# A change to a kernel

A Trainium2 kernel in Tile. Each change is traced through the code before it is run; then its result is given, and at the end why.

## The inputs

From the reference program:

~~~python
D_MODEL = 1024
BATCH = 1
SEQ = 512
DEPTH = 2
DEC_BATCH = 8
DEC_SEQ = 1
PAST_LEN = 1024
PAGE_SIZE = 128
D_FF = 2816
CONV_CH = D_MODEL // 2
CONV_A_WIDTH = 31
LRU_CH = D_MODEL // 2
LRU_BLOCKS = 8
LRU_BLOCK = LRU_CH // LRU_BLOCKS
CONV_B_WIDTH = 4
LRU_C = 8.0
ATT_HEADS = 8
ATT_HD = 64
ATT_VD = 2 * ATT_HD
N_MEM = 256
XATT_HEADS = 4
XATT_HD = D_MODEL // XATT_HEADS
Q_BLOCK = 128
N_EVEN = (DEPTH + 1) // 2
N_ODD = DEPTH // 2
EPS = 1e-6
NEG_INF = -1e30
kernel_name = 'hybrid_conformer_rglru_diffattn_step'
~~~

The reference program's inputs, by name, type and shape:

~~~text
x_prompt: float32 [1, 512, 1024]
x_sample: float32 [8, 1, 1024]
state_conv_a: float32 [1, 8, 30, 512]
state_conv_b: float32 [1, 8, 3, 512]
state_lru: float32 [1, 8, 512]
cache_k: float32 [1, 80, 128, 8, 128]
cache_v: float32 [1, 80, 128, 8, 128]
cache_mem_k: float32 [2, 8, 256, 4, 256]
cache_mem_v: float32 [2, 8, 256, 4, 256]
page_table: int32 [8, 8]
mem_prompt: float32 [1, 256, 1024]
ffn1_g: float32 [2, 1024]
ffn1_w_in: float32 [2, 1024, 5632]
ffn1_w_out: float32 [2, 2816, 1024]
mix_g: float32 [2, 1024]
even_w_in: float32 [1, 1024, 2048]
conv_a_w: float32 [1, 31, 512]
conv_a_b: float32 [1, 512]
conv_a_ln_g: float32 [1, 512]
conv_a_ln_b: float32 [1, 512]
conv_b_w: float32 [1, 4, 512]
conv_b_b: float32 [1, 512]
lru_w_a: float32 [1, 8, 64, 64]
lru_b_a: float32 [1, 512]
lru_w_x: float32 [1, 8, 64, 64]
lru_b_x: float32 [1, 512]
lru_lambda: float32 [1, 512]
even_w_out: float32 [1, 1024, 1024]
attn_w_in: float32 [1, 1024, 3072]
lam_q1: float32 [1, 64]
lam_k1: float32 [1, 64]
lam_q2: float32 [1, 64]
lam_k2: float32 [1, 64]
attn_subln_g: float32 [1, 128]
attn_w_out: float32 [1, 1024, 1024]
xattn_g: float32 [2, 1024]
xattn_w_q: float32 [2, 1024, 1024]
xattn_w_kv: float32 [2, 1024, 2048]
xattn_w_out: float32 [2, 1024, 1024]
ffn2_g: float32 [2, 1024]
ffn2_w_in: float32 [2, 1024, 5632]
ffn2_w_out: float32 [2, 2816, 1024]
final_g: float32 [1024]
~~~

## The kernel

This version passes the check below. Parts that the changes do not touch are left out, as marked.

~~~python
import math
from contextlib import ExitStack
import concourse.bass as bass
import concourse.tile as tile
from concourse import mybir
from concourse.masks import make_identity
F32 = mybir.dt.float32
R32 = mybir.dt.float32r
BF16 = mybir.dt.bfloat16
I32 = mybir.dt.int32
AF = mybir.ActivationFunctionType
OP = mybir.AluOpType
AX = mybir.AxisListType
P = 128
D = 1024
KT = 8
T = 512
NS = 8
TT = T + NS
FF = 2816
FT = FF // P
# ... lines 22 to 24 left out
WB = 2
# ... lines 26 to 41 left out
def f32(ap):
    return ap.bitcast(F32)
def halves(ap, n):
    return ap.rearrange("p (s n) -> p s n", s=2, n=n)
class Weights:
    def __init__(self, nc, raw_pool, split_pool, plan, ahead_raw=4, ahead_split=2):
        self.nc, self.raw_pool, self.split_pool, self.plan = nc, raw_pool, split_pool, plan
        self.ahead_raw, self.ahead_split = ahead_raw, ahead_split
        self.raw, self.parts = {}, {}
        self.n_raw = self.n_split = self.at = 0
    def _load(self, i):
        src, nk = self.plan[i][1:3]
        t = self.raw_pool.tile([P, KT, P], F32, name="wraw", tag="wraw")
        self.nc.sync.dma_start(t[:, :nk, :], src)
        self.raw[i] = t
    def _split(self, i):
        nk, whole = self.plan[i][2:]
        raw = self.raw.pop(i)
        if whole:
            self.parts[i] = raw
            return
        hi = self.split_pool.tile([P, KT, P], R32, name="whi", tag="whi")
        lo = self.split_pool.tile([P, KT, P], R32, name="wlo", tag="wlo")
        self.nc.scalar.copy(hi[:, :nk], raw[:, :nk])
        self.nc.vector.tensor_sub(lo[:, :nk], raw[:, :nk], f32(hi[:, :nk]))
        self.parts[i] = (hi, lo)
    def load(self):
        while self.n_raw < min(len(self.plan), self.at + 1 + self.ahead_raw):
            self._load(self.n_raw)
            self.n_raw += 1
    def prime(self, ahead=None):
        self.load()
# ... lines 74 to 82 stand in the diff
class Background:
    def __init__(self):
        self.gens, self.rate, self.budget, self.busy = [], 0.0, 0.0, False
    def add(self, gen):
        self.gens.append(gen)
    def step(self):
        self.busy = True
        c = None
        while self.gens and c is None:
            try:
                c = next(self.gens[0])
            except StopIteration:
                self.gens.pop(0)
        self.busy = False
        return c
    def tick(self, us):
        if self.busy:
            return
        if not self.gens:
            self.budget = 0.0
            return
        self.budget += us * self.rate
        while self.budget > 0:
            c = self.step()
            if c is None:
                self.budget = 0.0
                return
            self.budget -= c
    def drain(self):
        while self.step() is not None:
            pass
class Filler:
    def __init__(self):
        self.gens, self.credit = [], 0.0
    def add(self, gen):
        self.gens.append(gen)
    def one(self):
        while self.gens:
            try:
                return next(self.gens[0])
            except StopIteration:
                self.gens.pop(0)
        return None
    def fill(self, us):
        self.credit += us
        while self.credit > 0:
            c = self.one()
            if c is None:
# ... lines 131 to 133 left out
    def until(self, cond):
        while not cond():
            assert self.one() is not None
    def all(self):
        while self.one() is not None:
            pass
def build(tc, a, outs):
    nc = tc.nc
    (o_yp, o_ys, o_pca, o_pcb, o_plru, o_pk, o_pv, o_pmk, o_pmv,
     o_sca, o_scb, o_slru, o_sk, o_sv) = outs
    ctx = ExitStack()
    V, S, G, PE = nc.vector, nc.scalar, nc.gpsimd, nc.tensor
    bg = Background()
    cst = ctx.enter_context(tc.tile_pool(name="cst", bufs=1))
    res = ctx.enter_context(tc.tile_pool(name="res", bufs=1))
    acts = ctx.enter_context(tc.tile_pool(name="acts", bufs=AB))
    wrawp = ctx.enter_context(tc.tile_pool(name="wrawp", bufs=4))
    wspl = ctx.enter_context(tc.tile_pool(name="wspl", bufs=WB))
    psp = ctx.enter_context(tc.tile_pool(name="psp", bufs=4, space=bass.MemoryType.PSUM))
    drp = ctx.enter_context(tc.tile_pool(name="drp", bufs=1, space=bass.MemoryType.DRAM))
    tmp = ctx.enter_context(tc.tile_pool(name="tmp", bufs=TB))
    def ps():
        return psp.tile([P, 2, 512], F32, name="ps", tag="ps")
    def t2(name="t2"):
        return tmp.tile([P, TT], F32, name=name, tag="t2")
    plan = []
    def wsrc(w, r0, nk, c0):
        return w[r0:r0 + nk * P, c0:c0 + P].rearrange("(k p) c -> p k c", p=P)
    def unit(key, w, r0, nk, c0, whole=False):
# ... lines 163 to 180 stand in the diff
    for i in range(8, 16):
        unit(("z", i), a["even_w_in"][0], 0, KT, i * P)
    plan_sq("kv0", a["xattn_w_kv"][0], 16, whole=True)
    plan_sq("mo0", a["even_w_out"][0], 2)
    plan_sq("kv1", a["xattn_w_kv"][1], KV1_EARLY, whole=True)
# ... lines 186 to 193 stand in the diff
    for h in range(KT):
        unit(("ak", h), a["attn_w_in"][0], 0, KT, D + h * P)
        unit(("av", h), a["attn_w_in"][0], 0, KT, 2 * D + h * P)
        for o in kv1_of.get(h, ()):
            unit(("kv1", o), a["xattn_w_kv"][1], 0, KT, o * P, True)
    plan_sq("mo1", a["attn_w_out"][0])
    plan_sq("xq1", a["xattn_w_q"][1])
    plan_sq("xo1", a["xattn_w_out"][1])
    plan_ffn("f2_1", a["ffn2_w_in"][1], a["ffn2_w_out"][1], CHUNKS_LAST)
    ws = Weights(nc, wrawp, wspl, plan)
# ... lines 204 to 209 left out
    xT = [res.tile([P, TT], F32, name=f"x{k}") for k in range(KT)]
# ... lines 211 to 214 left out
    def gcol(which, l, k):
        base = {"ffn1": 0, "mix": 16, "xattn": 32, "ffn2": 48, "final": 64}[which]
        c = base + l * 8 + k
        return gains[:, c:c + 1]
    caB = prmB[:, 0:4]
    lnG = prmB[:, 4:8]
    lnB = prmB[:, 8:12]
    cbB = prmB[:, 12:16]
    lbA = prmB[:, 16:20]
    lbX = prmB[:, 20:24]
    lamT = prmB[:, 24:28]
# ... lines 226 to 239 stand in the diff
                if len(self.act) == k:
                    self.act.append((acts.tile([P, TT], R32, name="ah", tag="ah"),
                                     acts.tile([P, TT], R32, name="al", tag="al")))
                ah, al = self.act[k]
                g = gcol(self.which, self.l, k)
                S.activation(ah[:, c0:c1], x, AF.Copy, scale=g)
                V.scalar_tensor_tensor(al[:, c0:c1], x, g, f32(ah[:, c0:c1]), op0=OP.mult, op1=OP.subtract)
        def square(self, k, c0=0, c1=TT):
            x = xT[k][:, c0:c1]
            if k == 0:
                S.activation(self.ss[:, c0:c1], x, AF.Square)
            else:
                sq = t2("sq")
                S.activation(sq[:, c0:c1], x, AF.Square)
                V.tensor_add(self.ss[:, c0:c1], self.ss[:, c0:c1], sq[:, c0:c1])
        def rstd(self, c0=0, c1=TT):
            if (c0, c1) not in self.done and (0, TT) not in self.done:
                todo = [r for r in ((0, T), (T, TT)) if r not in self.done and c0 <= r[0] and r[1] <= c1]
                if len(todo) == 2:
                    todo = [(0, TT)]
                for r in todo:
                    self._finish(*r)
                    self.done.add(r)
                self.done.add((c0, c1))
            return self._rstd[:, c0:c1]
        def _finish(self, c0, c1):
            n = (c1 - c0) // 2
            p = ps()
            for s in range(2):
                PE.matmul(p[:, s, :n], ones, self.ss[:, c0 + s * n:c0 + (s + 1) * n], start=True, stop=True)
            sd = t2("sd")
            S.activation(halves(sd[:, c0:c1], n), p[:, :, :n], AF.Sqrt, bias=eps_t, scale=1.0 / D)
            V.reciprocal(self._rstd[:, c0:c1], sd[:, c0:c1])
    H2 = TT // 2
    def mmq(p, hl, act, j, n, first, last):
        hi, lo = hl
        ah, al = act
        for m, (w, x) in enumerate(((hi, ah), (hi, al), (lo, ah))):
            for s in range(2):
                PE.matmul(p[:, s, :n], w[:, j, :], x[:, s * n:(s + 1) * n],
                          start=first and m == 0, stop=last and m == 2)
        us = 6 * n / 2340.0
        bg.tick(us)
        return us
    def mm3(p, hl, act, n, ks=None):
        ks = list(range(len(act)) if ks is None else ks)
        for j, k in enumerate(ks):
            mmq(p, hl, act[k], k, n, j == 0, j == len(ks) - 1)
    def mm3_gen(p, hl, act, n):
        for k in range(len(act)):
            yield mmq(p, hl, act[k], k, n, k == 0, k == len(act) - 1)
    def new_pair():
        return (acts.tile([P, TT], R32, name="ah", tag="ah"), acts.tile([P, TT], R32, name="al", tag="al"))
    def split(src, c0=0, c1=TT):
        hi, lo = new_pair()
        S.copy(hi[:, c0:c1], src[:, c0:c1])
        V.tensor_sub(lo[:, c0:c1], src[:, c0:c1], f32(hi[:, c0:c1]))
        return hi, lo
    split_act = []
    def split_psum(p, n):
        hi, lo = new_pair()
        split_act.append(S.copy(halves(hi[:, :2 * n], n), p[:, :, :n]))
        V.tensor_sub(halves(lo[:, :2 * n], n), p[:, :, :n], halves(f32(hi[:, :2 * n]), n))
        return hi, lo
    def scaled(p, rstd, name, out=None):
        n = rstd.shape[-1] // 2
# ... lines 306 to 311 stand in the diff
            cols = T if lag and ci < LAG else TT
            n = cols // 2
            if lag and ci == LAG:
                lag()
            hs = []
            for f in range(f0, f0 + nf):
                pg = ps()
                mm3(pg, ws.next((tag, "g", f)), act, n)
                pu = ps()
                mm3(pu, ws.next((tag, "u", f)), act, n)
                g = scaled(pg, nrm.rstd(0, cols), "g")
                S.activation(g[:, :cols], g[:, :cols], AF.Silu)
                u = scaled(pu, nrm.rstd(0, cols), "u")
                V.tensor_mul(u[:, :cols], g[:, :cols], u[:, :cols])
                hs.append(split(u, 0, cols))
            last = ci == len(chunks) - 1
            for o in range(KT):
                p = ps()
                mm3(p, ws.next((tag, "o", f0, o)), hs, n)
                x = halves(xT[o][:, :cols], n)
                V.scalar_tensor_tensor(x, p[:, :, :n], 0.5, x, op0=OP.mult, op1=OP.add)
                if last:
                    post(o)
    def to_rows(srcs, dst):
        for c, s in enumerate(srcs):
            n = s.shape[-1]
            PE.transpose(dst[:n, c // 4, (c % 4) * P:(c % 4 + 1) * P], s, ident)
    def row_scale(nrm, out, mult):
        r = nrm.rstd(0, TT) if (0, TT) in nrm.done else nrm.rstd(0, T)
# ... lines 341 to 343 left out
        V.tensor_scalar(out, p[:, 0, :].rearrange("p (t c) -> p t c", t=4)[:, :, 0], mult, None, op0=OP.mult)
# ... lines 345 to 347 left out
    def mem_kv(l, memT, pool, units):
        pend = None
        def finish(o, kv, p):
# ... lines 351 to 353 left out
            S.copy(kvt, p[:, 1, :256].rearrange("p (t c) -> p t c", t=2))
            c = (o % 8) * P
            if o < 8:
                nc.sync.dma_start(scrK[l][o * P:(o + 1) * P, :], kv)
                dst = o_pmk[l, 0].rearrange("t h d -> t (h d)")
            else:
                nc.sync.dma_start(scrV[l].rearrange("(t p) d -> p t d", p=P)[:, :, c:c + P], kvt)
                dst = o_pmv[l, 0].rearrange("t h d -> t (h d)")
            nc.sync.dma_start(dst.rearrange("(t p) d -> p t d", p=P)[:, :, c:c + P], kvt)
        for o in units:
            p = ps()
            w = ws.next((f"kv{l}", o))
            for k in range(KT):
                PE.matmul(p[:, 0, :256], w[:, k, :], memT[:, k, :], start=k == 0, stop=k == KT - 1)
                bg.tick(0.43)
                if k == 2 and pend:
                    finish(*pend)
                    pend = None
                yield 0.43
            kv = pool.tile([P, 256], F32, name="kv", tag="kv", bufs=1)
            S.copy(kv, p[:, 0, :256])
# ... lines 375 to 381 stand in the diff
            S.dma_start(rg[16 * n:16 * n + r], src.rearrange("(r c) -> r c", c=P))
        xin = []
        for tb in range(4):
            xi = sp.tile([P, D], F32, name=f"xin{tb}")
            nc.sync.dma_start(xi, a["x_prompt"][0, tb * P:(tb + 1) * P, :])
            xin.append(xi)
        xis = sp.tile([NS, D], F32, name="xis")
        S.dma_start(xis, a["x_sample"][:, 0, :])
        ws.load()
        pg = ps()
        PE.transpose(pg[:, 0, :72], rg, ident[:72, :72])
        for k in range(KT):
            PE.transpose(pg[:, 1, k * NS:(k + 1) * NS], xis[:, k * P:(k + 1) * P], ident[:NS, :NS])
        V.tensor_copy(gains, pg[:, 0, :72])
        for k in range(KT):
            S.copy(xT[k][:, T:], pg[:, 1, k * NS:(k + 1) * NS])
        n0 = Norm("ffn1", 0)
        px = [ps() for _ in range(4)]
        for tb in range(4):
            for k in range(KT):
                PE.transpose(px[k // 2][:, k % 2, tb * P:(tb + 1) * P], xin[tb][:, k * P:(k + 1) * P], ident)
        ws.prime(0)
        for k in range(KT):
            e = (V.tensor_copy if k // 2 % 2 == 0 else S.copy)(xT[k][:, :T], px[k // 2][:, k % 2, :])
            n0.parts(k)
        with tc.issue_after(e.ins):
# ... lines 408 to 423 stand in the diff
            pg = ps()
            PE.transpose(pg[:, 0, :45], rb, ident[:45, :45])
            PE.transpose(pg[:, 0, 64:188], rc, ident[:124, :124])
            PE.transpose(pg[:, 0, 192:224], rh, ident[:32, :32])
            V.tensor_copy(prmB, pg[:, 0, :45])
            V.tensor_copy(cw.rearrange("p t i -> p (t i)"), pg[:, 0, 64:188])
            V.tensor_copy(h0T.rearrange("p b i -> p (b i)"), pg[:, 0, 192:224])
            yield 0.1
# ... lines 432 to 438 stand in the diff
        def big(tag):
            return acts.tile([P, TT], F32, name="big" + tag, tag=tag)
        with tc.tile_pool(name="mix0", bufs=1) as mp:
            us = mp.tile([P, 4, NS, W_A], F32, name="us")
            rs = mp.tile([P, 4, NS, 4], F32, name="rs")
            ue = mp.tile([P, 4, 30 + T], F32, name="ue")
            re = mp.tile([P, 4, 3 + T], F32, name="re")
# ... lines 446 to 452 left out
            for nm in ("lru_w_a", "lru_w_x"):
# ... lines 454 to 458 left out
                gh = mp.tile([P, 4, P], R32, name=nm + "h")
                gl = mp.tile([P, 4, P], R32, name=nm + "l")
                S.copy(gh, gw)
                V.tensor_sub(gl, gw, f32(gh))
                gws.append((gh, gl))
# ... lines 464 to 467 left out
            def prep():
                for i in range(4):
                    p = ps()
                    for q in range(2):
                        PE.transpose(p[:, 0, q * 120:(q + 1) * 120], hist[:, q, i * P:(i + 1) * P], ident[:120, :120])
                    V.tensor_copy(us[:, i, :, 0:30], p[:, 0, :240].rearrange("p (b t) -> p b t", t=30))
                    yield 0.4
                p = ps()
                for i in range(4):
                    PE.transpose(p[:, 0, i * 24:(i + 1) * 24], histb[:, i * P:(i + 1) * P], ident[:24, :24])
                V.tensor_copy(rs[:, :, :, 0:3], p[:, 0, :96].rearrange("p (i b t) -> p i b t", i=4, t=3))
                yield 0.4
                for kk in range(0, KT, 2):
                    p = ps()
                    for j in range(2):
                        for tb in range(2):
                            PE.transpose(p[:, j, tb * P:(tb + 1) * P], mem[:, tb, (kk + j) * P:(kk + j + 1) * P], ident)
                    S.copy(memT[:, kk:kk + 2, :], p[:, :, :256])
                    yield 0.7
            memT = mp.tile([P, KT, 256], F32, name="memT")
            acc, mix = [big("ah") for _ in range(4)], [None] * 8
            prod = mp.tile([P, NS, W_A], F32, name="prod")
            def conv(ii):
                for i in ii:
                    S.activation(acc[i][:, :T], ue[:, i, 0:T], AF.Identity, scale=cw[:, 0, i:i + 1],
                                 bias=caB[:, i:i + 1])
                for t in range(1, W_A):
                    for i in ii:
                        V.scalar_tensor_tensor(acc[i][:, :T], ue[:, i, t:t + T], cw[:, t, i:i + 1], acc[i][:, :T],
                                               op0=OP.mult, op1=OP.add)
                        yield 0.6
                for i in ii:
                    V.tensor_mul(prod, us[:, i], cw[:, None, :, i].to_broadcast([P, NS, W_A]))
                    V.reduce_sum(acc[i][:, T:], prod, axis=AX.X)
                    V.tensor_scalar(acc[i][:, T:], acc[i][:, T:], caB[:, i:i + 1], None, op0=OP.add)
                    yield 0.9
            bg.rate = 0.4
            bg.add(prep())
            for i in range(4):
                pv = ps()
                mm3(pv, ws.next(("z", i)), act, H2)
                val = scaled(pv, nrm.rstd(), "val")
                pgt = ps()
                mm3(pgt, ws.next(("z", 4 + i)), act, H2)
                gt = scaled(pgt, nrm.rstd(), "gt")
# ... lines 513 to 515 left out
                if i == 1:
                    bg.add(conv((0, 1)))
            bg.rate = R_M
            for i in range(4):
                p = ps()
                mm3(p, ws.next(("z", 8 + i)), act, H2)
                t = scaled(p, nrm.rstd(), "br")
                S.copy(re[:, i, 3:], t[:, :T])
                S.copy(rs[:, i, :, 3], t[:, T:])
            ch = mp.tile([P, 4], F32, name="ch")
            cc = mp.tile([P, 4], F32, name="cc")
            def decay():
                sm = mp.tile([P, 5, 4], F32, name="sm")
                e_, z_, z2_, ac, rl = (sm[:, j, :] for j in range(5))
                V.tensor_scalar(rl, lamT, -1.0, 0.0, op0=OP.mult, op1=OP.max)
                V.scalar_tensor_tensor(e_, lamT, -1.0, lamT, op0=OP.mult, op1=OP.min)
                S.activation(e_, e_, AF.Exp)
                V.tensor_scalar(z_, e_, 2.0, None, op0=OP.add)
# ... lines 534 to 537 left out
                for m in (15, 13, 11, 9, 7, 5, 3, 1):
                    V.tensor_mul(ac, ac, z2_)
                    V.tensor_scalar(ac, ac, 1.0 / m, None, op0=OP.add)
                    yield 0.3
                V.tensor_mul(ac, ac, z_)
                V.scalar_tensor_tensor(rl, ac, 2.0, rl, op0=OP.mult, op1=OP.add)
                V.tensor_scalar(ch, rl, 4.0, None, op0=OP.mult)
                V.tensor_scalar(cc, rl, -8.0, None, op0=OP.mult)
                yield 0.3
            ge = [big("ah") for _ in range(4)]
            hl = mp.tile([P, 4, 1 + NS], F32, name="hl")
            def lru():
                yield from decay()
                xr = [big("al") for _ in range(4)]
                gr = [big("ah") for _ in range(4)]
                gi = [big("al") for _ in range(4)]
                for i in range(4):
                    S.activation(xr[i][:, :T], re[:, i, 0:T], AF.Identity, scale=cbW[:, i:i + 1], bias=cbB[:, i:i + 1])
                    V.tensor_scalar(xr[i][:, T:], rs[:, i, :, 0], cbW[:, i:i + 1], cbB[:, i:i + 1],
                                    op0=OP.mult, op1=OP.add)
                for i0 in (0, 2):
# ... lines 559 to 566 left out
                    for i in (i0, i0 + 1):
                        xh, xl = split(xr[i])
# ... lines 569 to 600 left out
            def norm_a():
                def channel_mean(src):
                    s1 = t2("cm")
# ... lines 604 to 644 left out
            bg.drain()
# ... lines 646 to 653 left out
            bg.drain()
# ... lines 655 to 696 left out
    class Pages:
        def __init__(self, pool, bufs):
            self.slots, self.k, self.loads, self.t = [(pool, bufs)] * bufs, 0, [], {}
            self.n = self.at = 0
# ... lines 701 to 704 left out
        def add(self, loads):
# ... lines 706 to 708 left out
        def next(self):
            while self.n < min(len(self.loads), self.at + len(self.slots)):
                pool, bufs = self.slots[self.k]
                self.k = (self.k + 1) % len(self.slots)
                t = pool.tile([P, D], F32, name="page", tag="pg", bufs=bufs)
                self.loads[self.n](t)
                self.t[self.n] = t
                self.n += 1
            t = self.t.pop(self.at)
            self.at += 1
            return t
# ... lines 720 to 729 left out
        for o, (_, nk) in enumerate(units):
# ... lines 731 to 794 left out
    def xattn_sample(l, qs, pool, dst, pages):
        qd = rows_to_dram(qs, pool, f"qxd{l}")
        yield 1.0
        sc = pool.tile([P, 2, 32], F32, name="xsc", tag="xsc", bufs=1)
# ... lines 799 to 849 left out
    class XHead:
        def __init__(self, l, pool, h, q, rs16):
            self.l, self.pool, self.h, self.q, self.rs16 = l, pool, h, q, rs16
            kr = pool.tile([P, 2, 256], F32, name="kvr", tag="kvr", bufs=2)
            nc.sync.dma_start(kr, scrK[l].rearrange("(f p) t -> p f t", p=P)[:, 2 * h:2 * h + 2, :])
            self.kp = pool.tile([P, 2, 2, 256], R32, name="kvs", tag="kvs", bufs=4)
            S.copy(self.kp[:, 0], kr)
            V.tensor_sub(self.kp[:, 1], kr, f32(self.kp[:, 0]))
            vr = pool.tile([P, 2, 256], F32, name="kvr", tag="kvr", bufs=2)
            nc.sync.dma_start(vr, scrV[l].rearrange("(t p) d -> p t d", p=P)[:, :, h * 256:(h + 1) * 256])
            self.vp = pool.tile([P, 2, 2, 256], R32, name="kvs", tag="kvs", bufs=4)
            S.copy(self.vp[:, 0], vr)
            V.tensor_sub(self.vp[:, 1], vr, f32(self.vp[:, 0]))
        def scores(self):
            p = ps()
            for qb in range(4):
                dst = p[:, qb // 2, (qb % 2) * 256:(qb % 2 + 1) * 256]
# ... lines 867 to 877 left out
            for qb in range(4):
                S.activation(pr[:, qb, :], pv[:, qb, :], AF.Exp, bias=st[:, 1, qb:qb + 1],
                             scale=self.rs16[:, qb:qb + 1], accum_out=st[:, 2, qb:qb + 1])
            V.reciprocal(st[:, 3], st[:, 2])
            for qb in range(4):
                V.tensor_scalar(pr[:, qb, :], pr[:, qb, :], st[:, 3, qb:qb + 1], None, op0=OP.mult)
            bg.tick(2.6)
        def weights(self):
# ... lines 886 to 889 left out
            self.wh = self.pool.tile([P, 2, T], R32, name="wTh", tag="wTh", bufs=1)
            self.wl = self.pool.tile([P, 2, T], R32, name="wTl", tag="wTl", bufs=1)
            S.copy(self.wh, pt)
            V.tensor_sub(self.wl, pt, f32(self.wh))
            bg.tick(0.9)
        def values(self):
# ... lines 896 to 904 left out
            for dt in range(2):
                hi, lo = new_pair()
                S.copy(hi[:, :T], po[:, dt, :])
                V.tensor_sub(lo[:, :T], po[:, dt, :], f32(hi[:, :T]))
                out.append((hi, lo))
            bg.tick(2.6)
            return out
    class OutProj:
        def __init__(self, tag, O, post):
            self.tag, self.O, self.post, self.early = tag, O, post, []
        def start(self):
            self.early = [(ps(), ws.next((self.tag, o))) for o in range(2)]
            for k in range(KT):
                for o in range(2):
                    while len(self.O) <= k:
# ... lines 920 to 922 left out
        def finish(self):
            for o in range(KT):
                if o < 2:
                    p = self.early[o][0]
                else:
                    p = ps()
                    mm3(p, ws.next((self.tag, o)), self.O, 256)
                x = halves(xT[o][:, :T], 256)
                V.tensor_add(x, p[:, :, :256], x)
                self.post(o, 0, T)
    def xattn(l, nrm, nnext, pool, cols, on_q, extra, first):
        act, n = nrm.act, cols // 2
# ... lines 935 to 937 left out
        def proj(h):
            pair = []
            for f in (2 * h, 2 * h + 1):
                p = ps()
                yield from mm3_gen(p, ws.next((f"xq{l}", f)), act, n)
                if f == 0:
                    nrm.rstd(0, cols)
                pair.append(split_psum(p, n))
                on_q(f, p)
            q[h] = pair
        for h in range(4):
            if h < first:
                for _ in proj(h):
                    pass
            else:
                fl.add(proj(h))
        O = []
        op = OutProj(f"xo{l}", O, nnext.tile_)
        extra(fl)
        fl.add(op.start())
        fl.fill(2.7)
        row_scale(nrm, rs16, 1.0 / 16)
        heads = []
        for h in range(5):
            if h < 4:
                fl.until(lambda: h in q)
                heads.append(XHead(l, pool, h, q.pop(h), rs16))
# ... lines 965 to 973 left out
    def xattn0(nrm, nnext):
        with tc.tile_pool(name="xa0", bufs=2) as pool:
            qs = pool.tile([P, KT, NS], F32, name="qs", tag="qs", bufs=1)
            os_ = pad32(pool, "pad")
            def on_q(f, p):
                V.tensor_mul(qs[:, f, :], p[:, 1, H2 - NS:H2], nrm.rstd()[:, T:])
            pages = Pages(pool, PGB0)
            wo = sq_units(a["xattn_w_out"][0])
            pages.add(mem_loads(0) + unit_loads(wo))
            def chain():
                yield from xattn_sample(0, qs, pool, os_, pages)
                p = yield from small_linear(os_, wo, pool, pages)
                for k in range(KT):
                    V.tensor_add(xT[k][:, T:], xT[k][:, T:], p[:, k, :])
                    nnext.tile_(k, T, TT)
                yield 1.0
            def extra(fl):
                def g():
                    bg.add(chain())
                    yield 0.0
                fl.add(g())
            bg.rate = R_X0
            xattn(0, nrm, nnext, pool, TT, on_q, extra, XF0)
            bg.drain()
# ... lines 998 to 1005 stand in the diff
    comb = cst.tile([64, 32], F32, name="comb")
    V.tensor_add(comb, ident[:64, 0:32], ident[:64, 32:64])
    ind = cst.tile([P, 2], F32, name="ind")
    V.memset(ind, 0.0)
    for m in range(2):
        V.memset(ind[64 * m:64 * m + 64, m:m + 1], 1.0)
    idx = cst.tile([P, 64], I32, name="idx")
    lamc = cst.tile([P, 4], F32, name="lamc")
    gsub = cst.tile([P, 1], F32, name="gsub")
    V.tensor_scalar(gsub, sublnG, 1.0 - LAM_INIT, None, op0=OP.mult)
    with tc.tile_pool(name="l1c", bufs=1) as lp:
        jp = lp.tile([P, P], F32, name="jp")
        G.iota(jp, pattern=[[1, P]], base=0, channel_multiplier=-1, allow_small_or_imprecise_dtypes=True)
        V.tensor_scalar(maskb, jp, 0.0, NEG, op0=OP.is_gt, op1=OP.mult)
# ... lines 1020 to 1022 left out
        G.dma_start(pti, a["page_table"].rearrange("b j -> (b j)")[None, :].to_broadcast([P, 64]))
        ptf = lp.tile([P, 64], F32, name="ptf")
        V.tensor_copy(ptf, pti)
        V.tensor_scalar(idx, ptf, 128.0, pr_, op0=OP.mult, op1=OP.add)
        lq = lp.tile([P, 4, 64], F32, name="lq")
        for j, nm in enumerate(("lam_q1", "lam_k1", "lam_q2", "lam_k2")):
            G.dma_start(lq[:, j, :], a[nm].to_broadcast([P, 64]))
        for j in range(2):
            V.tensor_mul(lq[:, 2 * j, :], lq[:, 2 * j, :], lq[:, 2 * j + 1, :])
            V.reduce_sum(lamc[:, j:j + 1], lq[:, 2 * j, :], axis=AX.X)
        S.activation(lamc[:, 0:2], lamc[:, 0:2], AF.Exp)
        V.tensor_sub(lamc[:, 2:3], lamc[:, 1:2], lamc[:, 0:1])
        V.tensor_scalar(lamc[:, 2:3], lamc[:, 2:3], -LAM_INIT, None, op0=OP.add)
        V.memset(lamc[0:32, 3:4], 1.0)
# ... lines 1037 to 1044 stand in the diff
        kc = a["cache_k"][0].rearrange("n p h d -> (n p) (h d)")
        vc = a["cache_v"][0].rearrange("n p h d -> (n p) (h d)")
        def pload(src, b, j):
            def f(t):
                G.indirect_dma_start(out=t, out_offset=None, in_=src,
                                     in_offset=bass.IndirectOffsetOnAxis(ap=idx[:, b * 8 + j:b * 8 + j + 1], axis=0))
            return f
        att = pool.tile([P, KT, NS], F32, name="atts", tag="atts", bufs=1)
        pn = pool.tile([P, KT, NS], F32, name="pn", tag="pn", bufs=1)
        order = []
        for g in range(2):
            bj = [(b, j) for b in range(4 * g, 4 * g + 4) for j in range(8)]
            order.append(bj)
        seq = [("k", 0)] * 32 + [("k", 1)] * K1
        nk, nv = 32 - K1, 32
        while nk or nv:
            if nk:
                seq.append(("k", 1))
                nk -= 1
            for _ in range(V_PER_K):
                if nv:
                    seq.append(("v", 0))
                    nv -= 1
        seq += [("v", 1)] * 32
        its = {(c, g): iter(order[g]) for c in "kv" for g in range(2)}
        pages.add([pload(kc if x[0] == "k" else vc, *next(its[x])) for x in seq])
        page_order()
        w_all = [None, None]
        def k_steps(g):
            sc = pool.tile([P, 8, 64], F32, name="sc", tag="sc", bufs=2)
            def reduce(b, j, pr):
                V.reduce_sum(sc[:, j, :].rearrange("p (m h b) -> p h m b", m=2, h=8)[:, :, :, b % 4],
                             pr.rearrange("p (h m d) -> p h m d", h=8, m=2), axis=AX.X)
            for b, j in order[g]:
                if j == 0:
                    bq = pool.tile([P, D], F32, name="bq", tag="bq")
                    G.dma_start(bq, qd[b:b + 1, :].to_broadcast([P, D]))
                kt = pages.next()
# ... lines 1083 to 1087 left out
            w_all[g] = sc
        def softmax(g):
            sc = w_all[g]
            p = ps()
            for j in range(8):
                PE.transpose(p[:64, j // 4, (j % 4) * P:(j % 4 + 1) * P], sc[:, j, :], ident)
# ... lines 1094 to 1105 left out
            V.tensor_scalar(nm_, mx, -0.125, None, op0=OP.mult)
            yield 1.6 * C_T
            pm = pool.tile([64, 2, 512], F32, name="pm", tag="pr", bufs=PRB)
            S.activation(pm, p[:64], AF.Exp, bias=nm_, scale=0.125, accum_out=l_)
            S.activation(pnew, snew, AF.Exp, bias=nm_, scale=0.125)
# ... lines 1111 to 1114 left out
            V.tensor_scalar(pm, pm, r_, None, op0=OP.mult)
# ... lines 1116 to 1120 left out
            PE.matmul(p[:, 1, 0:32], pnew.to_broadcast([64, P]), comb, start=True, stop=True)
# ... lines 1122 to 1124 left out
            S.copy(w[:, :8], pv[:, :, :32])
            S.copy(w[:, 8], p[:, 1, 0:32])
# ... lines 1127 to 1129 left out
        def v_steps(g):
# ... lines 1131 to 1134 left out
            for b, j in order[g]:
                jj = b % 4
                vt = pages.next()
                for h in range(8):
                    c = 32 * (h % 4)
                    PE.matmul(p[c:c + 1, h // 4, jj * P:(jj + 1) * P],
                              w[:, j, h * 4 + jj:h * 4 + jj + 1], vt[:, h * P:(h + 1) * P],
                              start=(j == 0 and jj == 0), stop=(j == 7), skip_group_check=True,
# ... lines 1143 to 1149 left out
        held = 0.0
        for x in seq:
            if x == ("v", 0) and count[x] == 0:
                while not ready():
                    yield 0.5
                yield from softmax(0)
                yield next(steps[x])
            if x == ("v", 1) and count[x] == 0:
                yield from softmax(1)
                yield next(steps[x])
            c = next(steps[x])
# ... lines 1161 to 1182 left out
    def layer1(nrm, nx, nf, sp):
# ... lines 1184 to 1209 left out
        for f0, nf_ in CHUNKS_LAST[:LAG]:
# ... lines 1211 to 1229 left out
        with tc.tile_pool(name="at1", bufs=2) as pool:
# ... lines 1231 to 1294 left out
            O = []
# ... lines 1296 to 1299 left out
            wt, state = {}, {}
            def blks(t, qb):
                return t[:, qb:3 * min(qb, 2) + qb + 1:3, :]
            def A(h, qb):
# ... lines 1304 to 1328 left out
            def B(h, qb):
                if qb == 0:
                    for part in "hl":
                        wt[part] = pool.tile([P, 10, P], R32, name="wt" + part, tag="wt" + part, bufs=1)
# ... lines 1333 to 1344 left out
            def C(h):
# ... lines 1346 to 1355 left out
            def E(h):
# ... lines 1357 to 1361 left out
                hi, lo = new_pair()
# ... lines 1363 to 1390 left out
        with tc.tile_pool(name="xa1", bufs=2) as pool, tc.tile_pool(name="pgx", bufs=2) as px:
# ... lines 1392 to 1395 left out
        def lag():
            bg.drain()
# ... lines 1398 to 1423 left out
    nf = Norm("ffn2", 1)
    nl = Norm("final", 0, hilo=False)
    with ExitStack() as ctx2:
        sp = ctx2.enter_context(tc.tile_pool(name="smp", bufs=2))
        lag, pages = layer1(nmix, nx, nf, sp)
        pages.more(ctx2.enter_context(tc.tile_pool(name="late", bufs=2)), PGL)
        bg.rate = R_F
        calls = []
        xg = []
        def post(o):
            if not calls:
                bg.drain()
                calls.append(1)
            xg.append(acts.tile([P, TT], F32, name="xg", tag="ah"))
            if o < KT - 1:
                nl.tile_(o)
                e = S.activation(xg[o], xT[o], AF.Copy, scale=gcol("final", 0, o))
                if o == 1:
                    with tc.issue_after(e.ins):
                        S.preload_act_table_set("sqrt_and_others")
            else:
                V.tensor_scalar(xg[o], xT[o], gcol("final", 0, o), None, op0=OP.mult)
        ffn("f2_1", nf, post, CHUNKS_LAST, lag)
    with tc.tile_pool(name="fin", bufs=2) as pool:
# ... lines 1448 to 1453 left out
        def sums(src, first):
# ... lines 1455 to 1493 left out
def kernel(**inputs):
# ... lines 1495 to 1503 left out
    outs = [nc.dram_tensor(f"out_{i}_dram", shape, mybir.dt.from_np(_np.dtype(dtype)), kind="ExternalOutput").ap()
# ... lines 1505 to 1509 left out
    return tuple(g.reshape(s).astype(d, copy=False) for g, (s, d) in zip(got, _OUTS))
~~~

## The check

Each version is built for the chip and then run in the instruction-level simulator with its race detector on. The run must end, and the outputs must be finite and agree with the reference within bounds. A version can fail by a data race, a semaphore race, a deadlock, NaN or inf, wrong values, a read of memory that it has not written, or a refusal by the build. The simulator fills memory that was never written with NaN and refuses most reads of bytes that still belong to an earlier tile. Tile gives a tile its slot at its first write; tiles of one tag take their slots in the order in which the code first writes them, while other ready work may be reordered; a deadlock over slots is found when the kernel is built. The race detector takes semaphore waits and drains, with what follows from them, as order. Queue order serves between TensorE's matmuls and transposes, except in the row-tile case below; on another engine it does not order a compute instruction's write after an earlier compute instruction's read, whatever the distance. It also counts as data races, when nothing orders them, two engines on one PSUM bank and 32-partition quadrant, reads included; two matmuls from different row tiles of one tiling mode into one bank and quadrant; and two Pool instructions in which different Q7 cores both read or both write the same 16 partitions, the cores being counted from each operand's start partition. A wait on an engine's compute instruction covers its earlier compute instructions. Most reads of SBUF or PSUM bytes last written under another tensor's name are refused, padding included.

## Change 1, to the kernel above

~~~diff
--- before.py
+++ after.py
@@ -74,9 +74,9 @@
         while self.n_split < min(len(self.plan), self.at + 1 + (self.ahead_split if ahead is None else ahead)):
             self._split(self.n_split)
             self.n_split += 1
-    def next(self, key):
+    def next(self, key, ahead=None):
         assert self.plan[self.at][0] == key, (self.plan[self.at][0], key)
-        self.prime()
+        self.prime(ahead)
         hl = self.parts.pop(self.at)
         self.at += 1
         return hl
@@ -163,18 +163,20 @@
         plan.append((key, wsrc(w, r0, nk, c0), nk, whole))
     CHUNKS = [(0, 8), (8, 8), (16, 6)]
     CHUNKS_LAST = [(16, 6), (0, 8), (8, 8)]
+    PLAIN = {"f1_0": (0, 1, 8, 16), "f2_0": (0, 1, 8, 16), "f1_1": (0, 8, 16)}
     LAG = 2
-    def plan_ffn(tag, win, wout, chunks=CHUNKS):
+    def plan_ffn(tag, win, wout, chunks=CHUNKS, plain=None):
         for f0, nf in chunks:
             for f in range(f0, f0 + nf):
-                unit((tag, "g", f), win, 0, KT, f * P)
-                unit((tag, "u", f), win, 0, KT, FF + f * P)
+                whole = plain is not None and f not in plain
+                unit((tag, "g", f), win, 0, KT, f * P, whole)
+                unit((tag, "u", f), win, 0, KT, FF + f * P, whole)
             for o in range(KT):
                 unit((tag, "o", f0, o), wout, f0 * P, nf, o * P)
     def plan_sq(tag, w, n=KT, o0=0, whole=False):
         for o in range(o0, n):
             unit((tag, o), w, 0, KT, o * P, whole)
-    plan_ffn("f1_0", a["ffn1_w_in"][0], a["ffn1_w_out"][0])
+    plan_ffn("f1_0", a["ffn1_w_in"][0], a["ffn1_w_out"][0], plain=PLAIN["f1_0"])
     for i in range(4):
         unit(("z", i), a["even_w_in"][0], 0, KT, i * P)
         unit(("z", 4 + i), a["even_w_in"][0], 0, KT, (4 + i) * P)
@@ -186,8 +188,8 @@
     plan_sq("mo0", a["even_w_out"][0], KT, 2)
     plan_sq("xq0", a["xattn_w_q"][0])
     plan_sq("xo0", a["xattn_w_out"][0])
-    plan_ffn("f2_0", a["ffn2_w_in"][0], a["ffn2_w_out"][0])
-    plan_ffn("f1_1", a["ffn1_w_in"][1], a["ffn1_w_out"][1])
+    plan_ffn("f2_0", a["ffn2_w_in"][0], a["ffn2_w_out"][0], plain=PLAIN["f2_0"])
+    plan_ffn("f1_1", a["ffn1_w_in"][1], a["ffn1_w_out"][1], plain=PLAIN["f1_1"])
     plan_sq("aq", a["attn_w_in"][0])
     kv1_of = {h: range(KV1_EARLY + (16 - KV1_EARLY) * (h - 1) // 7, KV1_EARLY + (16 - KV1_EARLY) * h // 7)
               for h in range(1, KT)}
@@ -226,14 +228,16 @@
     cbW = prmB[:, 28:44]
     sublnG = prmB[:, 44:45]
     class Norm:
-        def __init__(self, which, l, hilo=True):
-            self.which, self.l, self.hilo = which, l, hilo
+        def __init__(self, which, l, hilo=True, seven=None):
+            self.which, self.l, self.hilo, self.seven = which, l, hilo, seven
             self.act, self.done = [], set()
             self.ss = res.tile([P, TT], F32, name="ssum", tag="ssum", bufs=1)
             self._rstd = res.tile([P, TT], F32, name="rstd", tag="rstd", bufs=1)
         def tile_(self, k, c0=0, c1=TT):
             self.parts(k, c0, c1)
             self.square(k, c0, c1)
+            if self.seven and k % 2:
+                self.seven.operands(self, k // 2)
         def parts(self, k, c0=0, c1=TT):
             x = xT[k][:, c0:c1]
             if self.hilo:
@@ -306,6 +310,158 @@
         t = t2(name) if out is None else out
         V.tensor_mul(halves(t[:, :2 * n], n), p[:, :, :n], halves(rstd, n))
         return t
+    class Seven:
+        def __init__(self, pool):
+            self.pool = pool
+            self.T = {}
+        def operands(self, nrm, j):
+            e, o = xT[2 * j], xT[2 * j + 1]
+            ge, go = (gcol(nrm.which, nrm.l, k) for k in (2 * j, 2 * j + 1))
+            sc = self.pool.tile([P, 5, H2], F32, name="tsc", tag="tsc")
+            xo = t2("xo")
+            S.activation(sc[:, 0::4, :], e.rearrange("p (s n) -> p s n", s=2), AF.Copy, scale=ge)
+            S.activation(xo, o, AF.Copy, scale=go)
+            b22 = xo[:, H2:]
+            V.tensor_sub(sc[:, 0, :], sc[:, 4, :], sc[:, 0, :])
+            V.tensor_sub(sc[:, 1:3, :], sc[:, 0::4, :], b22[:, None, :].to_broadcast([P, 2, H2]))
+            V.tensor_add(sc[:, 3, :], xo[:, :H2], sc[:, 1, :])
+            hi = self.pool.tile([P, 4, H2], R32, name="th", tag=f"th{j}")
+            lo = self.pool.tile([P, 4, H2], R32, name="tl", tag=f"tl{j}")
+            S.copy(hi, sc[:, :4])
+            V.tensor_sub(lo, sc[:, :4], f32(hi))
+            self.T[j] = (hi, lo)
+        def prep(self, tag, f, out):
+            g = ws.next((tag, "g", f), 0)
+            u = ws.next((tag, "u", f), 0)
+            a11, a12 = g[:, 0::2, :], g[:, 1::2, :]
+            a21, a22 = u[:, 0::2, :], u[:, 1::2, :]
+            def pair(tag, pool, shape, bufs=None):
+                kw = {} if bufs is None else {"bufs": bufs}
+                return tuple(pool.tile(shape, R32, name=tag[0] + x, tag=tag[1] + x, **kw) for x in ("hi", "lo"))
+            s12 = self.pool.tile([P, 2, 4, P], F32, name="sums", tag="sums", bufs=2)
+            V.tensor_add(s12[:, 0], a21, a22)
+            yield
+            V.tensor_sub(s12[:, 1], a11, s12[:, 0])
+            gh, gl = (wspl.tile([P, KT, P], R32, name=x, tag=x) for x in ("whi", "wlo"))
+            S.copy(gh[:, :4], g[:, :4])
+            yield
+            S.copy(gh[:, 4:], g[:, 4:])
+            V.tensor_sub(gl, g, f32(gh))
+            yield
+            h12, l12 = pair("ss", self.pool, [P, 2, 4, P], 3)
+            S.copy(h12[:, 0], s12[:, 0])
+            S.copy(h12[:, 1], s12[:, 1])
+            V.tensor_sub(l12, s12, f32(h12))
+            yield
+            s43 = self.pool.tile([P, 2, 4, P], F32, name="sums", tag="sums", bufs=2)
+            V.tensor_add(s43[:, 0], a12, s12[:, 1])
+            yield
+            V.tensor_sub(s43[:, 1], a21, a11)
+            h43, l43 = pair("ss", self.pool, [P, 2, 4, P], 3)
+            S.copy(h43[:, 0], s43[:, 0])
+            yield
+            S.copy(h43[:, 1], s43[:, 1])
+            V.tensor_sub(l43, s43, f32(h43))
+            yield
+            h22, l22 = pair("ww", self.pool, [P, 4, P], 2)
+            S.copy(h22, a22)
+            V.tensor_sub(l22, a22, f32(h22))
+            out.update(a11=(gh[:, 0::2, :], gl[:, 0::2, :]), a12=(gh[:, 1::2, :], gl[:, 1::2, :]), a22=(h22, l22),
+                       s1=(h12[:, 0], l12[:, 0]), s2=(h12[:, 1], l12[:, 1]),
+                       s4=(h43[:, 0], l43[:, 0]), s3=(h43[:, 1], l43[:, 1]))
+        def product(self, dst, w, ops, first):
+            for j in range(4):
+                xh, xl = ops(j)
+                for m, (wt, x) in enumerate(((w[0], xh), (w[0], xl), (w[1], xh))):
+                    PE.matmul(dst[:, :H2], wt[:, j, :], x, start=first and j == 0 and m == 0,
+                              stop=j == 3 and m == 2, skip_group_check=True)
+            bg.tick(12 * H2 / 2340.0)
+        def run(self, nrm, w, step, before):
+            def b(k, s):
+                return lambda j: tuple(x[:, s * H2:(s + 1) * H2] for x in nrm.act[2 * j + k])
+            def t(i):
+                return lambda j: tuple(x[:, i, :] for x in self.T[j])
+            pa = ps()
+            A, B = pa[:, 0], pa[:, 1]
+            g, u = t2("g"), t2("u")
+            r = nrm.rstd()
+            self.product(A, w["a11"], b(0, 0), True)
+            step()
+            before()
+            S.copy(g[:, :H2], A[:, :H2])
+            self.product(B, w["s1"], t(0), True)
+            step()
+            S.copy(u[:, H2:], B[:, :H2])
+            self.product(A, w["s2"], t(1), False)
+            step()
+            S.copy(g[:, H2:], A[:, :H2])
+            self.product(B, w["s4"], b(1, 1), False)
+            step()
+            self.product(A, w["s3"], t(2), False)
+            S.copy(u[:, :H2], A[:, :H2])
+            V.tensor_add(g[:, H2:], g[:, H2:], B[:, :H2])
+            step()
+            pc = ps()
+            C = pc[:, 0]
+            self.product(C, w["a12"], b(1, 0), True)
+            V.tensor_add(u[:, H2:], u[:, :H2], u[:, H2:])
+            step()
+            self.product(A, w["a22"], t(3), False)
+            V.tensor_add(g[:, :H2], g[:, :H2], C[:, :H2])
+            V.tensor_mul(g, g, r)
+            S.activation(g, g, AF.Silu)
+            step()
+            def rest():
+                V.tensor_mul(u[:, :H2], g[:, :H2], A[:, :H2])
+                V.tensor_mul(u[:, H2:], g[:, H2:], u[:, H2:])
+                return split(u)
+            return rest
+    def ffn7(tag, nrm, post, seven, chunks=CHUNKS):
+        plain = PLAIN[tag]
+        for ci, (f0, nf) in enumerate(chunks):
+            hs, after = [], []
+            def rest():
+                while after:
+                    hs.append(after.pop(0)())
+            def outs():
+                ws.prime(0)
+                for _ in range(6):
+                    yield
+                ws.prime(1)
+            w = None
+            for f in range(f0, f0 + nf):
+                nxt, todo = {}, iter(())
+                def step():
+                    next(todo, None)
+                if f in plain:
+                    pg = ps()
+                    mm3(pg, ws.next((tag, "g", f)), nrm.act, H2)
+                    wu = ws.next((tag, "u", f))
+                    if f + 1 < f0 + nf and f + 1 not in plain:
+                        todo = seven.prep(tag, f + 1, nxt)
+                    pu = ps()
+                    for _ in mm3_gen(pu, wu, nrm.act, H2):
+                        step()
+                    g = scaled(pg, nrm.rstd(), "g")
+                    S.activation(g, g, AF.Silu)
+                    u = t2("u")
+                    V.tensor_mul(halves(u, H2), halves(g, H2), pu[:, :, :H2])
+                    hs.append(split(u))
+                else:
+                    todo = seven.prep(tag, f + 1, nxt) if f + 1 < f0 + nf else outs()
+                    after.append(seven.run(nrm, w, step, rest))
+                for _ in todo:
+                    pass
+                w = nxt
+            rest()
+            r = nrm.rstd()
+            for o in range(KT):
+                p = ps()
+                mm3(p, ws.next((tag, "o", f0, o)), hs, H2)
+                t = scaled(p, r, "t")
+                V.scalar_tensor_tensor(xT[o], t, 0.5, xT[o], op0=OP.mult, op1=OP.add)
+                if ci == len(chunks) - 1:
+                    post(o)
     def ffn(tag, nrm, post, chunks=CHUNKS, lag=None):
         act = nrm.act
         for ci, (f0, nf) in enumerate(chunks):
@@ -375,7 +531,13 @@
             pend = (o, kv, p)
         if pend:
             finish(*pend)
-    with tc.tile_pool(name="start", bufs=1) as sp:
+    with ExitStack() as ctx1:
+        sp = ctx1.enter_context(tc.tile_pool(name="start", bufs=1))
+        rb = sp.tile([45, P], F32, name="rb")
+        rc = sp.tile([124, P], F32, name="rc")
+        rh = sp.tile([32, P], F32, name="rh")
+        ctx2 = ExitStack()
+        sp = ctx2.enter_context(tc.tile_pool(name="xin", bufs=1))
         rg = sp.tile([72, P], F32, name="rg")
         for n, (nm, r) in enumerate((("ffn1_g", 16), ("mix_g", 16), ("xattn_g", 16), ("ffn2_g", 16), ("final_g", 8))):
             src = a[nm] if nm == "final_g" else a[nm].rearrange("l d -> (l d)")
@@ -408,16 +570,14 @@
             ws.prime(1)
         for k in range(KT):
             n0.square(k)
-        rb = sp.tile([45, P], F32, name="rb")
+        ctx2.close()
         r = 0
         for nm in ("conv_a_b", "conv_a_ln_g", "conv_a_ln_b", "conv_b_b", "lru_b_a", "lru_b_x", "lru_lambda"):
             G.dma_start(rb[r:r + 4], a[nm][0].rearrange("(r c) -> r c", c=P))
             r += 4
         G.dma_start(rb[28:44], a["conv_b_w"][0].rearrange("t (r c) -> (t r) c", c=P))
         G.dma_start(rb[44:45], a["attn_subln_g"])
-        rc = sp.tile([124, P], F32, name="rc")
         G.dma_start(rc, a["conv_a_w"][0].rearrange("t (r c) -> (t r) c", c=P))
-        rh = sp.tile([32, P], F32, name="rh")
         G.dma_start(rh, a["state_lru"][0].rearrange("b (r c) -> (b r) c", c=P))
         def start_params():
             yield 10.0
@@ -432,7 +592,10 @@
         bg.rate = 0.3
         bg.add(start_params())
         nmix = Norm("mix", 0)
-        ffn("f1_0", n0, nmix.tile_)
+        seven = Seven(ctx1.enter_context(tc.tile_pool(name="seven", bufs=1)))
+        for j in range(KT // 2):
+            seven.operands(n0, j)
+        ffn7("f1_0", n0, nmix.tile_, seven)
         bg.drain()
     def even_mixer(nrm, post):
         act = nrm.act
@@ -998,8 +1161,6 @@
     nf = Norm("ffn2", 0)
     xattn0(nx, nf)
     bg.rate = 0.3
-    n1 = Norm("ffn1", 1)
-    ffn("f2_0", nf, n1.tile_)
     idb = cst.tile([P, P], BF16, name="idb")
     V.tensor_copy(idb, ident)
     maskb = cst.tile([P, P], BF16, name="maskb")
@@ -1037,8 +1198,14 @@
         V.tensor_copy(lamc[32:64, 3:4], lamc[32:64, 2:3])
     neglam = lamc[:, 2:3]
     rowco = lamc[:64, 3:4]
-    nmix = Norm("mix", 1)
-    ffn("f1_1", n1, nmix.tile_)
+    with tc.tile_pool(name="seven", bufs=1) as pool:
+        seven = Seven(pool)
+        for j in range(KT // 2):
+            seven.operands(nf, j)
+        n1 = Norm("ffn1", 1, seven=seven)
+        ffn7("f2_0", nf, n1.tile_, seven)
+        nmix = Norm("mix", 1)
+        ffn7("f1_1", n1, nmix.tile_, seven)
     def self_attn_sample(qs, ks, vs, pool, dst, ready, pages, page_order):
         qd = rows_to_dram(qs, pool, "qad")
         yield 1.0
~~~

### Trace

1. Hunks, in order.
 - `Weights.next` gains `ahead`, passed to `prime`. It touches tags `wraw` (4 slots), `whi` and `wlo` (`WB = 2`).
 - `PLAIN` and `plan_ffn(plain=)` mark most g/u units `whole`, so they stay raw F32.
 - `Norm` gains `seven`; `tile_` calls `operands` on odd k.
 - `Seven` and `ffn7` are new. SBUF tags include `tsc`, `th{j}`, `tl{j}`, `sums`, `shi`/`slo` (3 slots), pool-local `whi`/`wlo` (2 slots) and `t2`. In PSUM, `pa` takes two banks and `pc` one.
 - The `start` pool is divided: `rb`, `rc`, `rh` stay in it, and the rest goes to `xin`, closed early.
 - `f1_0` runs through `ffn7`. `f2_0` moves behind the layer-1 constants, and both `f2_0` and `f1_1` now run in a second pool `seven`.

2. Plan against calls. For `f1_0`, f = 0 and 1 are plain: `next(g0)` splits units 0 to 2, `next(u0)` unit 3, `next(g1)` unit 4 (g2, whole, kept raw), `next(u1)` unit 5 (u2). `prep(2)` then calls `next(...,0)` twice; nothing new is split, and the keys match the plan. At f = 8, `next(g8)` hands on g9 and `next(u8)` hands on u9. `f1_1` has f = 0 plain and behaves like f = 8. At f = 7, `outs()` runs `prime(0)` and splits o0, then the seventh step runs `prime(1)` and splits o1. `run` contains seven `step()` calls, and `for _ in todo` drains any remainder.

3. Can `wraw` deadlock with ahead 0? `next(g,0)` at index i loads up to i+4, which needs the slot of raw i, whose readers come later in the code. The later DMA waits for those readers. They read raw g and u, besides tiles that the same `prep` made, and write `sums`, `whi`/`wlo` and `h22`/`l22`. None of them needs raw i+4 or i+5, so there is no cycle through this tag.

4. Other slots. For `whi` in `wspl`, gh(f+1) is written at step 2 of run(f). With two slots it replaces gh(f-1), or g1 when f = 1. The last reader of gh(f-1) is product a12 of run(f-1), already traced. For `shi`, the order is h12(f), h43(f), h12(f+1), h43(f+1). The fourth takes the slot of h12(f), whose readers are products s1 and s2. It is written at about step 6, after them. `ww` needs h22(f) until the last product of run(f), and the second slot holds h22(f+1). `sums` alternates s12 and s43, with every reader inside one prep. No cycle appears.

5. Delayed `rest`. It reads A(f), g(f), u(f) after product a11 of run(f+1). `t2()` for f+1 is called earlier, but the first write `S.copy(g[:, :H2], A[:, :H2])` follows `before()`, so g(f) and u(f) have been read by then. PSUM: pa(f), pc(f) and pa(f+1) make three of four slots, leaving one for the background. `hs` order: plain entries first, then `after.pop(0)` in f order, then a final `rest()` ahead of the output loop.

6. Algebra. `s12` holds S1 = a21+a22 and a11-S1 = -S2. `s43` holds a12-S2 = S4 and a21-a11 = -S3. In `operands`, `sc[:, 0::4]` is B11, B12 at indices 0 and 4. Then sc0 = B12-B11 = T1, sc1 = T1-B22 = -T2, sc2 = B12-B22 = -T3, sc3 = B21-T2 = -T4.
 - A = M1, saved in g left; B = M5, saved in u right.
 - A += S2·T2 gives U2, saved in g right; B += S4·B22.
 - A += S3·T3 gives U3, saved in u left; g right += B gives C12.
 - C = a12·B21; u right = U3+M5 = C22; A += a22·(-T4) gives C21; g left += C gives C11.
 All four blocks match the seven-product form, and both sign flips cancel in pairs.

7. Is the missing rstd on u an error? g is multiplied by r before Silu. u is not, in either branch, but the output does `t = scaled(p, r, "t")` before the 0.5 add. r depends on the token only, so it commutes with the contraction. `nmix._rstd` shares the one `rstd` slot, but its first write comes after this loop. Closed.

8. Accumulation bits. Does a later start destroy a partial sum? A and B are `pa[:, 0]` and `pa[:, 1]`, each `[P, 512]` F32, one whole 2 KiB bank. The Trainium skill's PSUM page says a first matmul clears bits over its whole bank and quadrants only. B's start therefore leaves A's bits set, and A's later products add. C starts in its own bank. Synchronised mid-group reads are allowed by the same page. The ScalarE read of A runs beside PE writes to B, another bank; the next product on A conflicts with that read, a same-bank dependency that Tile orders.

9. Operand legality. Each VectorE op has at most one PSUM tensor input: `g, B`, `g, C`, `g, A`, `halves(g), pu`. All start at partition 0. `l12 = s12 - h12` has three free dimensions, 2, 4, 128; the Trainium skill's DVE operand page gives the tensor-tensor layout three 3-D patterns, and partitions are counted separately. Matmul output is 260 columns, below 512. `sc0 = sc4 - sc0` is exactly in place, and the broadcast subtraction reads indices 0 and 4 and writes 1 and 2.

10. First writes. `hi` reads `sc[:, :4]`: indices 0 (activation, then sub), 1, 2, 3 are all written. g, u: both halves are written before use. `act` for `nf` is complete for both column ranges when `xattn0` returns and its background is drained. `seven.operands(nf, j)` comes after that. `n1.tile_(o)` at odd o runs after both xT tiles are updated. The new `th{j}` waits for the readers of the old one, all traced before the output loop.

11. Pools. `ctx2.close()` comes after the last traced use of `xin`, `xis`, `rg`. `rb`, `rc`, `rh` live in `start`, still open when `start_params` reads them. `seven` opens on top of `start`, so nesting order holds. The pool name `seven` is used twice, the first closed long before; no printed line makes that a fault.

12. Space. `seven` takes 5200 + 8·4160 + 8192 + 6·4096 + 4·2048 = 79440 bytes per partition before padding. `xT`, `ssum` and `rstd` take 20800, `wraw` 16384, `wspl` 16384, together 133008. `acts` takes 4160 per unit of `AB` and `tmp` 2080 per unit of `TB`. With `AB` at 16, the least that act plus hs need, the sum is 199568 of about 212992. That leaves about 13.4 KB for `tmp`, constants and, under the first `seven`, `rb`, `rc` and `rh` of `start`. `AB`, `TB` and some constants stand in omitted lines, so the total cannot be formed. It is tight, and it is the main residual risk.

13. Precision. Sums are formed in fp32 before the hi/lo cut, and every product keeps three terms. The extra error is a small multiple of the earlier rounding.

14. Weighing. No race, cycle, wrong sign or unwritten read follows from the printed lines. The riskiest new access is the delayed read of A, g and u in `rest`; `before()` preceding `S.copy(g[:, :H2], A[:, :H2])` closes it. A space refusal is possible but not shown. The forecast is a pass.

Verdict before the run: it passes the check (chance of passing: 75 in 100).

### Result

The version passed the check. It also gave the right result on a Trainium2 chip.

## Why change 1 passed

A near version deadlocked:

~~~text
DeadlockException: Deadlock detected!
Tile whi_1168 (needed by I-1170, InstTensorCopy from kernel.py::346) is waiting for a slot of tag 'whi' (without tag= or offset=, a tile's tag is its name) of pool 'wspl' (bufs=2); all of that tag's slots are held by whi_1136, whi_1142.
Tile wraw_1427 (needed by I-1428, InstDMACopy from kernel.py::55) is waiting for a slot of tag 'wraw' (without tag= or offset=, a tile's tag is its name) of pool 'wrawp' (bufs=4); all of that tag's slots are held by wraw_1134, wraw_1140, wraw_1369, wraw_870.
If the tiles on a line above must be live at the same time, raise bufs= for their tag or give some of them another tag.
[cut]
~~~

From that version to this one:

~~~diff
--- before.py
+++ after.py
@@ -75,7 +75,7 @@
             self._split(self.n_split)
             self.n_split += 1
-    def next(self, key):
+    def next(self, key, ahead=None):
         assert self.plan[self.at][0] == key, (self.plan[self.at][0], key)
-        self.prime()
+        self.prime(ahead)
         hl = self.parts.pop(self.at)
         self.at += 1
@@ -332,6 +332,6 @@
             self.T[j] = (hi, lo)
         def prep(self, tag, f, out):
-            g = ws.next((tag, "g", f))
-            u = ws.next((tag, "u", f))
+            g = ws.next((tag, "g", f), 0)
+            u = ws.next((tag, "u", f), 0)
             a11, a12 = g[:, 0::2, :], g[:, 1::2, :]
             a21, a22 = u[:, 0::2, :], u[:, 1::2, :]
@@ -424,4 +424,9 @@
                 while after:
                     hs.append(after.pop(0)())
+            def outs():
+                ws.prime(0)
+                for _ in range(6):
+                    yield
+                ws.prime(1)
             w = None
             for f in range(f0, f0 + nf):
@@ -444,6 +449,5 @@
                     hs.append(split(u))
                 else:
-                    if f + 1 < f0 + nf:
-                        todo = seven.prep(tag, f + 1, nxt)
+                    todo = seven.prep(tag, f + 1, nxt) if f + 1 < f0 + nf else outs()
                     after.append(seven.run(nrm, w, step, rest))
                 for _ in todo:
~~~

The riskiest place is the end of a chunk. There `prep` for the last pair claims a `whi` slot for `gh`, from the same two-slot `wspl` tag that serves the split output weights.

In the near version, `ws.next((tag, "g", f))` and the `u` call use the default `ahead_split=2`. With g7 at plan index i, the first call splits up to i+2, which is o0, and the second up to i+3, which is o1. Both `whi` slots are then taken before `S.copy(gh[:, :4], g[:, :4])`. The matmuls on o0 and o1 need all of `hs`, which needs run(7), which needs `gh`. The message shows this shape: `whi_1168` waits while `whi_1136` and `whi_1142` hold both slots. Line 346 of the message, counted from the hunk headers, is `S.copy(gh[:, :4], g[:, :4])`, so `whi_1168` is the pair's `gh`; the message does not name the units in the two held slots, but the order of first writes makes them o0 and o1. The `wraw` line is likely a consequence.

Here `ws.next((tag, "g", f), 0)` and its `u` twin split nothing ahead, so `gh` comes first. `outs()` then primes o0, which takes gh(6)'s slot, and primes o1 at the seventh step, after product `a12`, the last reader of gh(7). The deciding rule comes from the check's text and the message: slots go in first-write order, and a cycle is refused at build.

The trace in hindsight. The forecast was right. Steps 2 to 4 decided it, but in `whi` step 4 followed `gh` only against `gh` and g1; the o0 and o1 claims, where the near version breaks, appear in step 2 without a slot check.

Step 1: "pc one". `pc = ps()` is `[P, 2, 512]`, two banks; one is used.
Step 2: "`next(g0)` splits units 0 to 2". `ws.prime(0)` and `ws.prime(1)` had already split units 0 and 1; it splits only unit 2.
Step 4: "it replaces gh(f-1), or g1 when f = 1". The f = 1 case holds, but f = 2 is missed: the writes run g1, u1, gh2, gh3, so gh3 replaces u1, and there is no gh(1). The same holds after the plain f = 8, where gh9 replaces g8 and gh10 replaces u8.

Step 12's sums recount correctly; its doubt rested on left-out `AB` and `TB`, and the pass settles it. Step 13's rounding claim was an estimate, settled for these inputs.

To carry over. When a change claims tiles by hand from a pool that a prefetcher also fills, list the tag's first writes in code order at each phase end, and check that prefetched tiles whose readers depend on the hand-claimed one do not take all of that tag's slots first.
